# A change to a kernel

A Trainium2 kernel in Tile. Each change is traced through the code before it is run; then its result is given, and at the end why.

## The inputs

From the reference program:

~~~python
D_MODEL = 1024
BATCH = 1
SEQ = 256
DEPTH = 4
N_MIXERS = 3
NORM_EPS = 1e-6
HG_HEADS = 8
HG_DK = D_MODEL // HG_HEADS
HG_DV = D_MODEL // HG_HEADS
HG_HK = HG_HEADS * HG_DK
HG_HV = HG_HEADS * HG_DV
HG_CHUNK = 16
FOX_HEADS = 16
FOX_DH = D_MODEL // FOX_HEADS
FOX_BLOCK = 128
SSM_DI = 2 * D_MODEL
SSM_HEADDIM = 64
SSM_HEADS = SSM_DI // SSM_HEADDIM
SSM_GROUPS = 8
SSM_STATE = 128
SSM_CONV = 4
SSM_CHUNK = 64
SSM_CONV_DIM = SSM_DI + 2 * SSM_GROUPS * SSM_STATE
SSM_IN = 2 * SSM_DI + 2 * SSM_GROUPS * SSM_STATE + SSM_HEADS
PEER_HEADS = 8
PEER_NKEYS = 128
PEER_EXPERTS = PEER_NKEYS * PEER_NKEYS
PEER_DKEY = 256
PEER_HALF = PEER_DKEY // 2
PEER_TOPK = 16
PEER_TOKEN_BLOCK = 128
N_HGRN = (DEPTH + 2) // 3
N_FOX = (DEPTH + 1) // 3
N_SSM = DEPTH // 3
kernel_name = 'hgrn2_fox_ssd_peer_interleaved_trunk'
_drawn_inputs = setup_inputs
def setup_inputs(seed: int = 0) -> dict:
    key = jax.random.key(seed)
    k = jax.random.split(key, 24)
    f32 = jnp.float32
    def nrm(i, shape, scale):
        return jax.random.normal(k[i], shape, f32) * scale
    dsc = D_MODEL ** -0.5
    dt0 = jnp.exp(jax.random.uniform(k[15], (N_SSM, SSM_HEADS), f32, math.log(1e-3), math.log(1e-1)))
    return {
        'x': nrm(0, (BATCH, SEQ, D_MODEL), 1.0),
        'norm_mix': 1.0 + nrm(1, (DEPTH, D_MODEL), 0.02),
        'norm_ffn': 1.0 + nrm(2, (DEPTH, D_MODEL), 0.02),
        'norm_final': 1.0 + nrm(3, (D_MODEL,), 0.02),
        'hgrn_lb_logits': nrm(4, (DEPTH, HG_HK), 0.5),
        'hgrn_w_in': nrm(5, (N_HGRN, D_MODEL, 2 * HG_HK + 2 * HG_HV), dsc),
        'hgrn_gnorm': 1.0 + nrm(6, (N_HGRN, HG_DV), 0.02),
        'hgrn_w_out': nrm(7, (N_HGRN, HG_HV, D_MODEL), HG_HV ** -0.5),
        'fox_w_in': nrm(8, (N_FOX, D_MODEL, 3 * D_MODEL + FOX_HEADS), dsc),
        'fox_b_f': jax.random.uniform(k[9], (N_FOX, FOX_HEADS), f32, 1.0, 6.0),
        'fox_w_out': nrm(10, (N_FOX, D_MODEL, D_MODEL), dsc),
        'ssm_w_in': nrm(11, (N_SSM, D_MODEL, SSM_IN), dsc),
        'ssm_conv_w': nrm(12, (N_SSM, SSM_CONV, SSM_CONV_DIM), SSM_CONV ** -0.5),
        'ssm_conv_b': nrm(13, (N_SSM, SSM_CONV_DIM), 0.02),
        'ssm_dt_bias': dt0 + jnp.log(-jnp.expm1(-dt0)),
        'ssm_a_log': jnp.log(jax.random.uniform(k[14], (N_SSM, SSM_HEADS), f32, 1.0, 16.0)),
        'ssm_d': 1.0 + nrm(16, (N_SSM, SSM_HEADS), 0.1),
        'ssm_gnorm': 1.0 + nrm(17, (N_SSM, SSM_DI), 0.02),
        'ssm_w_out': nrm(18, (N_SSM, SSM_DI, D_MODEL), SSM_DI ** -0.5),
        'peer_w_q': nrm(19, (DEPTH, D_MODEL, PEER_HEADS * PEER_DKEY), dsc),
        'peer_keys': nrm(20, (DEPTH, PEER_HEADS, 2, PEER_NKEYS, PEER_HALF), PEER_HALF ** -0.5),
        'peer_u': nrm(21, (DEPTH, PEER_EXPERTS, D_MODEL), dsc),
        'peer_v': nrm(22, (DEPTH, PEER_EXPERTS, D_MODEL), 0.05),
    }
def setup_inputs(seed=0):
    import zlib
    import numpy as np
    out = dict(_drawn_inputs(seed))
    spreads = {}
    factors = {'norm_ffn': 7.294, 'norm_final': 3.001, 'hgrn_gnorm': 2.963, 'ssm_gnorm': 3.658}
    for name, (base, spread) in spreads.items():
        noise = np.random.default_rng([zlib.crc32(name.encode()), seed]).standard_normal(out[name].shape)
        drawn = base * np.exp(spread * noise) if base else spread * noise
        out[name] = __import__('jax').numpy.asarray(drawn.astype(out[name].dtype))
    for name, factor in factors.items():
        out[name] = (out[name] * factor).astype(out[name].dtype)
    return out
~~~

## The kernel

This version passes the check below. Parts that the changes do not touch are left out, as marked.

~~~python
from contextlib import ExitStack
from itertools import chain
import numpy as np
import concourse.bass as bass
import concourse.tile as tile
from concourse import mybir
from concourse._compat import with_exitstack
F32 = mybir.dt.float32
BF16 = mybir.dt.bfloat16
I32 = mybir.dt.int32
U32 = mybir.dt.uint32
U8 = mybir.dt.uint8
# ... lines 13 to 15 left out
P = 128
T = 256
D = 1024
DC = D // P
DEPTH = 4
EPS = 1e-6
UNIT = 2048
HALF = UNIT // 2
TOPK = 16
NQ = TOPK // 2
NGB = 7
NRAW = 2
STAGES = 2 * DEPTH
KIND = ("hg", "fox", "ssd", "hg")
EARLY = {"hg": (0, 2, 4, 5, 8, 12, 16, 10), "fox": (0, 4, 8, 2, 10, 6, 15), "ssd": (0, 4, 8, 6, 29, 16, 21)}
# ... lines 31 to 39 stand in the diff
CONST = {}
def _constants():
    p = np.arange(P)[:, None]
    f = np.arange(P)[None, :]
    chunk_f = f // 32
    tri = (p <= f)
    tri256 = (p <= np.arange(256)[None, :])
    mid = chunk_f * 32 + 15
# ... lines 48 to 58 left out
    parts = [
        ("rb", np.concatenate(rb, axis=1)),
        ("after", (p > f)),
        ("iota", np.broadcast_to(np.arange(TOPK)[None, :], (P, TOPK))),
# ... lines 63 to 73 left out
def _in_units(w):
# ... lines 75 to 77 left out
    return np.ascontiguousarray(a).reshape((n // 512) * (c // 4), P, UNIT)
def _out_units(w):
# ... lines 80 to 82 left out
    return np.ascontiguousarray(a).reshape((n // 512) * (c // 4), P, UNIT)
# ... lines 84 to 90 left out
UNITS = {}
def _layout(x, norm_mix, norm_ffn, norm_final, hgrn_lb_logits, hgrn_w_in, hgrn_gnorm, hgrn_w_out,
# ... lines 93 to 95 left out
    a["x"] = np.ascontiguousarray(x.reshape(2, P, D))
# ... lines 97 to 99 left out
    for j in range(2):
        a[f"hg{j}"] = np.concatenate([_in_units(cols(hgrn_w_in[j], 2, 3, 0, 1, 4, 5, 6, 7)), _out_units(hgrn_w_out[j])])
    w = fox_w_in[0]
    a["fox"] = np.concatenate([_in_units(cols(w, 4, 5, 0, 2, 1, 3)), _out_units(fox_w_out[0])])
# ... lines 104 to 110 left out
    a["keys"] = np.ascontiguousarray(peer_keys.transpose(0, 4, 1, 2, 3)).reshape(DEPTH, P, UNIT)
    a["uv"] = np.concatenate([peer_u.reshape(-1, D), peer_v.reshape(-1, D)], axis=1)
# ... lines 113 to 124 left out
    a["par"] = np.ascontiguousarray(np.concatenate([q for _, q in parts], axis=1))
# ... lines 126 to 128 left out
         _rows(ssm_a_log[0])], axis=1))
    for name in ("hg0", "fox", "ssm"):
        UNITS[name[:3].rstrip("0")] = a[name].shape[0]
    return a
@with_exitstack
def trunk(ctx: ExitStack, tc: tile.TileContext, d: dict, out: bass.AP):
    nc = tc.nc
    SB = bass.MemoryType.PSUM
# ... lines 137 to 143 stand in the diff
    ncst = sum(n for _, n in CONST.values())
    npar = sum(n for _, n in PARAMS.values())
# ... lines 146 to 152 stand in the diff
    for name, n in sizes:
        at_[name] = arena[:, o_:o_ + n]
        o_ += n
    HB = [at_["h0"], at_["h1"]]
# ... lines 157 to 163 stand in the diff
    S0 = spot[:, 0:HALF].rearrange("p (h c k) -> p h c k", h=4, c=2)
    dve = [0.0]
    class Vector:
        def __getattr__(self, name):
            def f(o, *a, **k):
                dve[0] += 0.17 + 0.00102 * max([o.free_size()] + [i.free_size() for i in a if hasattr(i, "free_size")])
                return getattr(nc.vector, name)(o, *a, **k)
            return f
# ... lines 172 to 187 left out
    after = C("after")
# ... lines 189 to 194 left out
    def mm(o, w, m, start, stop):
        pe[0] += max(0.27, 0.0017 * m.free_size())
        nc.tensor.matmul(o, w, m, start=start, stop=stop)
    def turn(o, i):
        pe[0] += 0.27
        nc.tensor.transpose(o, i, ident)
    lone = [True]
    def hidden(s):
        return HB[(s - 1) % 2 if s else 0][:, 0:D]
    def spare_of(s):
# ... lines 205 to 211 stand in the diff
            assert at[0] <= most, (kind, at[0], most)
            return mix[:, o:o + n]
        return al
    def outer(kind, t):
        at = [0 if t else MIX - len(LATE[kind]) * UNIT]
        most = len(EARLY[kind]) * UNIT if t else MIX
        def al(n):
            o = at[0]
            at[0] += n
            assert at[0] <= most, (kind, at[0], most)
            return mix[:, o:o + n]
        return al
    def place(l, i):
        kind = KIND[l]
        if i in EARLY[kind] and (l or i != EARLY[kind][7]):
            o = EARLY[kind].index(i) * UNIT
        elif i in LATE[kind]:
            o = MIX - (len(LATE[kind]) - LATE[kind].index(i)) * UNIT
        else:
            return None
        return mix[:, o:o + UNIT]
    def bank():
        return psp.tile([P, 512], F32, name="ps")
    stream = []
    places = []
    for l in range(DEPTH):
        nm = ("hg%d" % (l // 3), "fox", "ssm", "hg%d" % (l // 3))[l]
        n = UNITS[KIND[l] if KIND[l] != "ssd" else "ssm"]
        for t in range(2):
            stream += [(nm, i) for i in range(n)]
            stream += [("wq%d" % l, i) for i in range(8)]
# ... lines 243 to 250 stand in the diff
    for u in range(28, len(stream)):
        t, l, i, where = places[u]
        if where is not None and not t:
            k = KIND[l]
            token = ("early" if i in EARLY[k] else "soon" if i in SOON[k] else "next" if i in NEXT[k] else "late"), l
            if token not in asked:
                asked.add(token)
                order.append(token)
# ... lines 259 to 261 left out
    raws = {}
    pos = [0, 0]
    def loads():
        while order:
            u = order[-1]
            if u == "rest":
                nc.sync.dma_start(cst, d["const"])
                nc.sync.dma_start(par, d["par"])
            elif u == "keys":
                nc.sync.dma_start(keys, d["keys"][0].rearrange("p (g k) -> p g k", g=16))
            elif not isinstance(u, int):
                if u not in over:
                    return
            else:
                nm, i = stream[u]
                t, _, _, r = places[u]
                own = r is not None or u in homes
                if r is None and u in homes:
                    r = homes[u]
                    if any(homes.get(v) is r for v in raws):
                        return
                elif r is None and pos[0] < NRAW:
                    pos[0] += 1
                    r = rawp.tile([P, UNIT], F32, name="raw")
                elif r is None:
                    return
# ... lines 288 to 294 stand in the diff
            order.pop()
    def free(what):
        over.add(what)
        loads()
# ... lines 299 to 305 stand in the diff
            pos[0] -= not raws.pop(u)[1]
            loads()
    def project(nm, ub, names):
        for key in names:
            b = pjp.tile([P, 512], F32, name="pj")
            for c in range(DC):
                quarter(nm, lambda w: mm(b, xT[:, c], w, c == 0, c == DC - 1))
                if c == DC - 1:
                    ub[key] = b
                yield
    def out_project(nm, yT, acc):
        n = len(yT)
        for g in range(n // 4):
            for e in range(2):
                if g == 0:
                    acc.append(pjp.tile([P, 512], F32, name="pj"))
                for i in range(4 * g, 4 * g + 4):
                    quarter(nm, lambda w: mm(acc[e], yT[i], w, i == 0, i == n - 1))
                    yield
    deferred = []
    later = deferred.append
    def flush():
        fs = deferred[:]
        deferred.clear()
        for f in fs:
            f()
    def slot(*fs):
        for f in fs:
            f()
        yield
        flush()
        yield
    class Plan:
# ... lines 339 to 345 left out
        def half(self, n, gen, ahead=True):
            for _ in range(2):
# ... lines 348 to 353 left out
        def run(self, most, ahead):
            units = sorted(self.units, key=lambda u: u[0])
            units.reverse()
            for n in range(max(self.slots) + 1):
                ps, fs = self.slots.get(n, ((), ()))
                ps = list(reversed(ps))
# ... lines 360 to 362 left out
                while due(n) or ps:
                    us = ps[-1][0] if ps and not due(n) else 0.86
                    if done and done + us > most:
# ... lines 366 to 370 left out
                    if due(n):
                        units.pop()[2]()
                    else:
                        ps.pop()[1]()
                while due(n + ahead) and units[-1][1] and done + 0.86 <= most:
                    units.pop()[2]()
                    done += 0.86
                yield from slot(lambda: deferred.extend(fs))
    def turned(src, use, n=4):
        b = bank().rearrange("p (c t) -> p c t", c=4)
        for c in range(n):
            turn(b[:, c], src[:, c * P:(c + 1) * P])
        later(lambda: use(b))
    def normed(h, t, acc, row, xn, alone=False):
        st = wk2.tile([P, 4], F32, name="st")
# ... lines 386 to 389 left out
        def add(e):
            if not alone:
                tm(h[:, es[e]], acc[e], h[:, es[e]], op=OP.add)
            elif e:
                vec.tensor_copy(h[:, es[e]], acc[e])
            else:
                nc.scalar.copy(h[:, es[e]], acc[e])
        def square(e):
            act(xn[:, es[e]], src[e], AF.Square, accum_out=st[:, e:e + 1])
        def root():
            if last and t:
                act(r, st[:, 1:2], AF.Sqrt, scale=1.0 / D, bias=st[:, 3:4])
                return
            tm(r, st[:, 0:1], st[:, 1:2], op=OP.add)
            act(r, r, AF.Sqrt, scale=1.0 / D, bias=eps)
        def scale():
            vec.reciprocal(r, r)
            for e in range(2):
                if last and t and e:
                    act(xn[:, es[e]], row[:, es[e]], AF.Copy, scale=r)
                elif last and t:
                    vec.tensor_scalar(xn[:, es[e]], row[:, es[e]], r, None, op0=OP.mult)
                elif last:
# ... lines 413 to 417 left out
        def weighed(q, b):
            c = slice(4 * q, 4 * q + 4)
            tm(xT[:, c], b, weights[:, 8 * row + 4 * q:8 * row + 4 * q + 4].unsqueeze(2).to_broadcast([P, 4, P]), op=OP.mult)
        both = [lambda e=e: square(e) for e in range(2)]
        if last and t:
            both.insert(0, lambda: act(spare, eps, AF.Sqrt))
            for e in range(2):
                both.insert(2 + 2 * e, lambda e=e: tm(row[:, es[e]], src[e], row[:, es[e]], op=OP.mult))
            both.insert(3, lambda: vec.tensor_scalar(st[:, 3:4], st[:, 0:1], 1.0 / D, EPS, op0=OP.mult, op1=OP.add))
        elif acc is not None:
            adds = [lambda e=e: add(e) for e in range(2)]
            if alone:
                yield from slot(lambda: deferred.extend(adds))
            else:
                both = [adds[0], both[0], adds[1], both[1]]
                if lone[0]:
                    both.insert(2, lambda: act(spare, eps, AF.Sqrt))
        yield from slot(lambda: deferred.extend(both))
        for f in (root, scale):
            yield from slot(lambda: later(f))
        if not last:
            yield from slot(*(lambda q=q: turned(xn[:, es[q]], lambda b: weighed(q, b)) for q in range(2)))
    def hgrn(l, t, carry):
        j = l // 3
        al = middle("hg")
        K, S = carry["xn"], al(D)
        al = outer("hg", t)
        LF, SG = al(D), al(D)
        QT = SG.rearrange("p (h t) -> p h t", h=8)
# ... lines 447 to 449 left out
        EI, QM, KM, QX, KX = (al(512).rearrange("p (h n) -> p h n", h=4) for _ in range(5))
        TM = al(512)
        AT = al(D).rearrange("p (h t) -> p h t", h=8)
        V, KD = al(D), al(D)
# ... lines 454 to 456 left out
        ms = wk2.tile([P, 2, 4], F32, name="ms")
# ... lines 458 to 460 left out
        def bounds():
# ... lines 462 to 468 left out
            vec.tensor_reduce(w[:, :, 5:6], w[:, :, 0:4], axis=AX.X, op=OP.add)
            vec.tensor_reduce(w[:, :, 6:7], w[:, :, 1:l + 1], axis=AX.X, op=OP.add)
            vec.reciprocal(w[:, :, 5:6], w[:, :, 5:6])
            tm(w[:, :, 7:8], w[:, :, 6:7], w[:, :, 5:6], op=OP.mult)
            for q in range(2):
                b = bank()
                for k in range(4):
                    mm(b[:, k * P:(k + 1) * P], w[:, q * 4 + k, 7:8].to_broadcast([P, P]), ident, True, True)
                nc.scalar.copy(LB[:, sl[q]], b)
# ... lines 478 to 480 left out
        def forget(g):
            act(K[:, sl[g]], ub.pop("f%d" % g), AF.Sigmoid)
        def bounded(g):
            if j:
                tm(K[:, sl[g]], K[:, sl[g]], OMLB[:, sl[g]], op=OP.mult)
                tm(K[:, sl[g]], K[:, sl[g]], LB[:, sl[g]], op=OP.add)
        def logs():
            act(LF, K, AF.Ln)
        def inputs():
            vec.tensor_scalar(K, K, -1.0, 1.0, op0=OP.mult, op1=OP.add)
        def decay_to_end(g):
            b = bank()
            mm(b, after, LF[:, sl[g]], True, True)
            later(lambda: act(KD[:, sl[g]], b, AF.Exp))
        def decayed(g):
            tm(KD[:, sl[g]], KD[:, sl[g]], K[:, sl[g]], op=OP.mult)
        def queries(g):
            act(TM, ub.pop("q%d" % g), AF.Copy, scale=float(P) ** -0.5)
        def queries_turn(g):
            turned(TM, lambda b: nc.scalar.copy(QT[:, 4 * g:4 * g + 4], b))
        def values(g):
            nc.scalar.copy(V[:, sl[g]], ub.pop("v%d" % g))
        def exponents(q, k):
            o = 0 if t else P
            b = bank()
            mm(b[:, o:], LF[:, (4 * q + k) * P:(4 * q + k + 1) * P], rb[:, o:], True, True)
            later(lambda: act(E4[:, k, o:], b[:, o:], AF.Exp))
            later(lambda: act(EI[:, k], b[:, P:2 * P], AF.Exp, scale=-1.0))
# ... lines 509 to 516 left out
        def queries_factors(q):
            qt = QT[:, q * 4:q * 4 + 4]
# ... lines 519 to 525 left out
        def intra(q):
            ba = bank().rearrange("p (h n) -> p h n", h=4)
            for k in range(4):
                mm(ba[:, k], KM[:, k], QM[:, k], True, True)
                for i, c in ((0, 0), (1, 2)):
                    mm(ba[c * 32:c * 32 + 32, k, c * 32 + 32:c * 32 + 64], KX[:, k, i * 32:i * 32 + 32],
                       QX[:, k, i * 32:i * 32 + 32], True, True)
                mm(ba[0:64, k, 64:128], KX[:, k, 64:128], QX[:, k, 64:128], True, True)
            later(lambda: vec.copy_predicated(AT[:, q * 4:q * 4 + 4], trimask[:, None, :].to_broadcast([P, 4, P]), ba))
        def state(q):
            b = bank()
            for k in range(4):
                hs = slice((q * 4 + k) * P, (q * 4 + k + 1) * P)
                mm(b[:, k * P:(k + 1) * P], KD[:, hs], V[:, hs], True, True)
            later(lambda: nc.scalar.copy(S[:, q * 4:q * 4 + 4], b.rearrange("p (h v) -> p h v", h=4)))
        def heads_out(q):
            b = ob[q] = bank()
            for k in range(4):
                hh = q * 4 + k
                hs = slice(hh * P, (hh + 1) * P)
                o = b[:, k * P:(k + 1) * P]
                mm(o, AT[:, hh], V[:, hs], True, t == 0)
                if t:
                    mm(o, QE[:, hh], S[:, hh], False, True)
            later(lambda: act(TM, b, AF.Square))
        def heads_mean(q):
            vec.tensor_reduce(ms[:, q], TM.rearrange("p (h n) -> p h n", h=4), axis=AX.X, op=OP.add)
            act(ms[:, q], ms[:, q], AF.Sqrt, scale=1.0 / P, bias=eps)
        def heads_scale(q):
            vec.reciprocal(ms[:, q], ms[:, q])
            tm(Y[q].rearrange("p (h n) -> p h n", h=4), ob.pop(q).rearrange("p (h n) -> p h n", h=4),
               ms[:, q].unsqueeze(2).to_broadcast([P, 4, P]), op=OP.mult)
        def gates(g):
            sg, b = SG[:, sl[g]], ub.pop("g%d" % g)
            act(sg, b, AF.Tanh, scale=0.5)
            gate_in[g] = b
        def gated(g):
            sg = SG[:, sl[g]]
            stt(sg, sg, 1.0, gate_in.pop(g), op0=OP.add, op1=OP.mult)
# ... lines 565 to 568 left out
        nm = "hg%d" % j
        if l and not t:
            p.at(14, free, ("soon", l))
        p.halves(range(16), project(nm, ub, ["f0", "f1", "q0", "q1", "v0", "v1", "g0", "g1"]))
# ... lines 573 to 587 left out
        for q in range(2):
# ... lines 589 to 595 left out
            elif t == 0:
# ... lines 597 to 633 left out
    def small_proj(w_, bias, use, mem):
        z, *w = (mem[:, i * 32:i * 32 + 32] for i in range(4))
        wv = w_.rearrange("p (c n) -> p c n", c=DC)
        def first():
            b = bank()
            for c in range(DC):
                mm(b[:, 0:32], xT[:, c], wv[:, c], c == 0, c == DC - 1)
            later(lambda: tm(z, b[:, 0:32], PR(bias), op=OP.add))
        def steps():
            yield from log1p_exp(z, w)
# ... lines 644 to 646 left out
    def fox(l, t, carry):
        al = middle("fox")
# ... lines 649 to 651 left out
        KT, V = [al(D)], [al(D)]
        gmem = al(P)
        al = outer("fox", t)
        if t:
            V.append(al(D))
            KT.append(al(D))
        KT = [k.rearrange("p (b t) -> p b t", b=8) for k in KT]
        QT = al(8 * P).rearrange("p (b t) -> p b t", b=8)
        SC = [al(512).rearrange("p (i s) -> p i s", i=2) for _ in range(4)]
        PT = [al(512).rearrange("p (i s t) -> p i s t", i=2, s=2) for _ in range(2)]
        TM = [al(512) for _ in range(2)]
# ... lines 663 to 665 left out
        def forget(z, w):
            lf = LF[:, t]
            vec.tensor_scalar(lf, z, 0.0, -1.0, op0=OP.min, op1=OP.mult)
            stt(lf, w, 2.0, lf, op0=OP.mult, op1=OP.add)
        gate = small_proj(wf, "bf", forget, gmem)
        def values(g):
            nc.scalar.copy(V[t][:, g * 512:(g + 1) * 512], ub.pop("v%d" % g))
        def queries(g):
            act(TM[0], ub.pop("q%d" % g), AF.Copy, scale=0.125)
        def queries_turn(g):
            turned(TM[0], lambda b: nc.scalar.copy(QT[:, 4 * g:4 * g + 4], b))
        def keys_(g):
            nc.scalar.copy(TM[1], ub.pop("k%d" % g))
        def keys_turn(g):
            turned(TM[1], lambda b: nc.scalar.copy(KT[t][:, 4 * g:4 * g + 4], b))
        def scores(j):
            bs = [bank() for _ in range(2)]
            for i, b in enumerate(bs):
                hh = 2 * j + i
                if t == 0:
                    mm(b[:, 0:P], LF[:, 0, hh:hh + 1].to_broadcast([P, P]), tri, True, False)
                else:
                    mm(b[:, 0:T], LF[:, 0, hh:hh + 1].to_broadcast([P, P]), tri256, True, False)
                    mm(b[:, P:T], LF[:, 1, hh:hh + 1].to_broadcast([P, P]), tri, False, False)
            for i, b in enumerate(bs):
                ps = slice(i * 64, i * 64 + 64)
                for s in range(nk):
                    mm(b[:, s * P:(s + 1) * P], QT[ps, j], KT[s][ps, j], False, s == nk - 1)
            later(lambda: shares(j, bs))
        def shares(j, bs):
            sc = SC[j % 4][:, :, 0:nk * P]
            st = sts[j] = wk2.tile([P, 4], F32, name="fst", bufs=4)
            for i, b in enumerate(bs):
                tm(sc[:, i], b[:, 0:nk * P], neg256[:, T - nk * P:T], op=OP.add)
            vec.tensor_reduce(st[:, 0:2], sc, axis=AX.X, op=OP.max, negate=True)
            for i in range(2):
                act(sc[:, i], sc[:, i], AF.Exp, bias=st[:, i:i + 1], accum_out=st[:, 2 + i:3 + i])
        def scaled(j):
            st, sc = sts.pop(j), SC[j % 4][:, :, 0:nk * P]
            vec.reciprocal(st[:, 2:4], st[:, 2:4])
            for i in range(2):
                vec.tensor_scalar(sc[:, i], sc[:, i], st[:, 2 + i:3 + i], None, op0=OP.mult)
        def scores_turn(j):
            sc = SC[j % 4]
            b = bank().rearrange("p (i s t) -> p i s t", i=2, s=2)
            for i in range(2):
                for s in range(nk):
                    turn(b[:, i, s], sc[:, i, s * P:(s + 1) * P])
            later(lambda: nc.scalar.copy(PT[j % 2][:, :, 0:nk], b[:, :, 0:nk]))
        def out_heads(j):
            b = bank()
            for s in range(nk):
                for i in range(2):
                    hs = slice((2 * j + i) * 64, (2 * j + i + 1) * 64)
                    mm(b[i * 64:i * 64 + 64, 0:P], V[s][:, hs], PT[j % 2][:, i, s], s == 0, s == nk - 1)
            later(lambda: nc.scalar.copy(YT[:, j], b[:, 0:P]))
        p = Plan()
        p.halves(range(12), project("fox", ub, ["v0", "v1", "q0", "k0", "q1", "k1"]))
# ... lines 724 to 732 left out
        for j in range(8):
            n = 9 + j + j // 4
            p.pe(n, scores, j, us=2.5 if t else 1.05)
# ... lines 736 to 738 left out
        gen = out_project("fox", [YT[:, i] for i in range(8)], acc)
        p.halves([16, 17, 21], gen, False)
        p.halves([22], gen)
        yield from p.run(*MOST[2 * l + t])
        carry["acc"] = acc
    def ssd(l, t, carry):
        al = middle("ssd")
# ... lines 746 to 751 left out
        S = al(2 * D)
        al = outer("ssd", t)
# ... lines 754 to 756 left out
        XB = [al(512) for _ in range(2)]
# ... lines 758 to 760 left out
        LM = [al(T).rearrange("p (i s) -> p i s", i=2) for _ in range(3)]
        SM = [al(T).rearrange("p (i s) -> p i s", i=2) for _ in range(2)]
# ... lines 763 to 775 left out
        def steps(z, w):
            vec.tensor_scalar(DT, z, 0.0, None, op0=OP.max)
            stt(DT, w, 2.0, DT, op0=OP.mult, op1=OP.add)
            stt(DA, DT, -1.0, ea, op0=OP.mult, op1=OP.mult)
        gate = small_proj(wdt, "dtb", steps, RR)
        def suffix():
            b = bank()
            mm(b[:, 0:32], tri if t else after, DA, True, True)
            later(lambda: act(suf, b[:, 0:32], AF.Exp))
# ... lines 785 to 791 left out
        def evac(k):
            nc.scalar.copy(UT, ub.pop(k))
        def evac_turn(k):
            u, c = U[k % 2], slice(col(k), col(k) + 4)
            later(lambda: vec.tensor_copy(u[:, :, 0:3], HALO[:, c]))
            turned(UT, lambda b: nc.scalar.copy(u[:, :, 3:131], b))
# ... lines 798 to 804 left out
        def taps(k, half):
            u, dst = U[k % 2], block(k)
            for s in (1, 2, 3):
                for i in (2 * half, 2 * half + 1):
                    b = col(k) + i
                    stt(dst[:, i], u[:, i, 3 - s:131 - s], cw[:, b, 3 - s:4 - s], dst[:, i], op0=OP.mult, op1=OP.add)
            if half:
                act(TH, dst, AF.Tanh)
        def silu(k):
            stt(block(k), TH, 1.0, block(k), op0=OP.add, op1=OP.mult)
        def products(j):
            b = bank().rearrange("p (g s) -> p g s", g=4)
            for i in range(2):
                mm(b[:, i], BT[:, 2 * j + i], CT[:, 2 * j + i], True, True)
            later(lambda: tm(CB, b[:, 0:2], tri[:, None, :].to_broadcast([P, 2, P]), op=OP.mult))
        def steps_of(x, j, w):
            return (x.rearrange("p (h c) -> p h c", h=8), w[:, 8 * j:8 * j + 8].unsqueeze(2).to_broadcast([P, 8, 64]))
        def inputs_turn(j):
            b = bank()
# ... lines 824 to 828 left out
            later(inputs)
        def before(j):
            b = bank()
            for i in range(2):
                g = 2 * j + i
                mm(b[:, i * T:(i + 1) * T], CT[:, g], S[:, g * T:(g + 1) * T], True, True)
# ... lines 835 to 837 left out
            later(use)
        def keys_turn(j):
            b = bank().rearrange("p (g s) -> p g s", g=4)
            for i in range(2):
                turn(b[:, i], BT[:, 2 * j + i])
            later(lambda: nc.scalar.copy(BK, b[:, 0:2]))
# ... lines 844 to 846 left out
        def state(j):
            b = bank()
            for i in range(2):
                mm(b[:, i * T:(i + 1) * T], BK[:, i], XB[j % 2][:, i * T:(i + 1) * T], True, True)
            later(lambda: nc.scalar.copy(S[:, j * 512:(j + 1) * 512], b))
# ... lines 852 to 854 left out
        def decay(q):
            b = bank().rearrange("p (i s) -> p i s", i=4)
            for i in range(2):
                mm(b[:, i], SM[q % 2][:, i], tri, True, True)
            later(lambda: act(LM[q % 3], b[:, 0:2], AF.Exp))
# ... lines 860 to 862 left out
        def head_out(q):
            b = bank()
            o = (q % 4) * P
            if t:
                mm(b[:, 0:P], YB[:, o:o + P], ident, True, False)
            for i in range(2):
                mm(b[i * 64:i * 64 + 64, 0:P], XB[q // 4 % 2][:, o + i * 64:o + i * 64 + 64], LM[q % 3][:, i], t == 0, True)
            later(lambda: stt(XT[:, q], XT[:, q], sd[:, q:q + 1], b[:, 0:P], op0=OP.mult, op1=OP.add))
        def gates(g):
            b = gate_in[g] = ub.pop("z%d" % g)
            act(Z[g], b, AF.Tanh, scale=0.5)
        def gates_times(g):
            stt(Z[g], Z[g], 1.0, gate_in.pop(g), op0=OP.add, op1=OP.mult)
        def gates_turn(g):
            y = XT[:, 4 * g:4 * g + 4]
            turned(Z[g], lambda b: stt(y, y, 0.5, b, op0=OP.mult, op1=OP.mult))
            later(lambda: act(SQ, y, AF.Square))
        def group_norm(g):
            b = sums[g] = bank()[:, 0:T]
            for i in range(2):
                for k in range(2):
                    mm(b[:, i * P:(i + 1) * P], C("mean128").to_broadcast([P, P]), SQ[:, 2 * i + k], k == 0, k == 1)
        def group_root(g):
            act(RR, sums.pop(g), AF.Sqrt, scale=0.5, bias=eps)
# ... lines 887 to 892 left out
        ins = [n for n in range(11) for _ in range(2)] + [11, 12, 13, 14, 15, 16, 17, 17, 18, 18]
# ... lines 894 to 922 left out
        for q, n in enumerate(heads):
# ... lines 924 to 931 left out
        for j, n in enumerate([24, 26, 29, 31]):
            p.pe(n, gates_turn, j)
            p.pe(n + 1, group_norm, j)
            p.at(n + 1, group_root, j)
            p.at(n + 2, group_scale, j)
        gen2 = out_project("ssm", [XT[:, i] for i in range(16)], acc)
        for n in range(62, 78):
            p.half(n // 2, gen2, False)
        yield from p.run(*MOST[2 * l + t])
# ... lines 941 to 947 stand in the diff
        QB = spare_of(s)[:, 0:512]
        QT = spare_of(s)[:, 512:D].rearrange("p (g t) -> p g t", g=4)
        def evac(g):
            nc.scalar.copy(QB, ub.pop(g))
        due = []
        def turns(g):
# ... lines 954 to 974 stand in the diff
                for c in range(2 * hh, 2 * hh + 2):
                    o = slice(c * P, c * P + P)
                    for k in range(DC):
# ... lines 978 to 988 stand in the diff
            yield from alone()
        p = Plan()
        gs = range(0 if s else 1, 4)
        p.halves(range(2 * len(gs)), project("wq%d" % l, ub, gs))
        for i, g in enumerate(gs):
            p.at(2 * i + 1, evac, g)
            p.pe(2 * i + 2, turns, g)
            p.pe(2 * i + 3, score, g, us=1.05)
        for n, _ in enumerate(p.run(*MOST[s])):
# ... lines 998 to 1000 left out
    def top16(chains):
        for k in range(2):
            r = slice(8 * k, 8 * k + 8)
            for dv, di, src in chains:
                vec.max(dv[:, r], src)
            yield
            for dv, di, src in chains:
                vec.max_index(di[:, r], dv[:, r], src)
            yield
            if k == 0:
                for dv, di, src in chains:
# ... lines 1012 to 1019 stand in the diff
            return
        yield from top16([(sv[:, c], si[:, c], raw(s, hh)[:, c]) for c in range(2)])
        vec.tensor_copy(sf, si)
        over_tops.add((s, hh))
    def route(s, hh):
        l = s // 2
# ... lines 1026 to 1032 stand in the diff
        cs = cs.rearrange("p (a b) -> p a b", a=TOPK)
        ix = wk2.tile([P, 2, NQ], I32, name="ix", bufs=4)
        gs = wk2.tile([P, 2, 2, NQ], F32, name="gs", bufs=4)
        gt = wk2.tile([P, 4], F32, name="gt")
        ig = wk2.tile([P, 2, TOPK], F32, name="ig", bufs=1)
        m, z, r = (gt[:, i:i + 1] for i in range(3))
        igv = ig.rearrange("p c (q j) -> p c q j", j=2)
        places = [(slice(j * 64, j * 64 + 64), g, slice(g * 64, g * 64 + 64), j) for g in range(2) for j in range(2)]
        def sums(n):
            o = cs[:, 0:n, 0:n] if n == TOPK else cs.rearrange("p a b -> p (a b)")[:, 0:n * n].rearrange("p (a b) -> p a b", a=n)
            tm(o, sv[:, 0, 0:n].unsqueeze(2).to_broadcast([P, n, n]), sv[:, 1, 0:n][:, None, :].to_broadcast([P, n, n]),
               op=OP.add)
            return o.rearrange("p a b -> p (a b)")
        def parts(k, bits):
            vec.tensor_scalar(ab[:, 0, k], ti[:, k], bits, None, op0=OP.logical_shift_right)
            vec.tensor_scalar(ab[:, 1, k], ti[:, k], 2 ** bits - 1, None, op0=OP.bitwise_and)
            vec.tensor_copy(af[:, :, k], ab[:, :, k])
        def chosen(k, n):
            w = k.stop - k.start
            e = eq[:, :, 0:w, 0:n]
            tm(e, C("iota")[:, None, None, 0:n].to_broadcast([P, 2, w, n]), af[:, :, k].unsqueeze(3).to_broadcast([P, 2, w, n]),
               op=OP.is_equal)
            yield
            tm(e, e, sf[:, :, None, 0:n].to_broadcast([P, 2, w, n]), op=OP.mult)
            yield
            vec.tensor_reduce(af[:, :, k], e, axis=AX.X, op=OP.add)
            vec.tensor_scalar(ig[:, 0, k], af[:, 0, k], float(P), float(l * P * P), op0=OP.mult, op1=OP.add)
            tm(ig[:, 0, k], ig[:, 0, k], af[:, 1, k], op=OP.add)
# ... lines 1061 to 1067 stand in the diff
                vec.max_index(di[:, a], dv[:, a], src)
            few = sums(8)
            vec.tensor_copy(sf[:, :, a], si[:, :, a])
            vec.max(ts[:, a], few)
            vec.max_index(ti[:, a], ts[:, a], few)
            parts(a, 3)
            yield from chosen(a, 8)
            for o, g, i, j in places:
                vec.tensor_copy(ix[o, g, 0:4], igv[i, 0, 0:4, j])
            got[s, hh] = ix, gs, 4
            yield
            for dv, di, src in sides:
                vec.match_replace(src, dv[:, a], src, -3.0e38)
            for dv, di, src in sides:
# ... lines 1082 to 1087 stand in the diff
            vec.max(ts[:, b], many)
            vec.max_index(ti[:, b], ts[:, b], many)
            vec.tensor_scalar(m, ts[:, 0:1], -1.0, None, op0=OP.mult)
            act(ig[:, 1], ts, AF.Exp, bias=m, accum_out=z)
            parts(b, 4)
            yield from chosen(b, TOPK)
            for o, g, i, j in places:
                vec.tensor_copy(ix[o, g, 4:8], igv[i, 0, 4:8, j])
            vec.reciprocal(r, z)
            vec.tensor_scalar(ig[:, 1], ig[:, 1], r, None, op0=OP.mult)
            for o, g, i, j in places:
                vec.tensor_copy(gs[o, g, 1], igv[i, 1, :, j])
        else:
            every = sums(TOPK)
            yield
            yield from top16([(ts, ti, every)])
            parts(slice(0, TOPK), 4)
# ... lines 1105 to 1107 left out
            yield from chosen(slice(0, TOPK), TOPK)
            vec.reciprocal(r, z)
            vec.tensor_scalar(ig[:, 1], ig[:, 1], r, None, op0=OP.mult)
            yield
            for o, g, i, j in places:
                vec.tensor_copy(gs[o, g], igv[i, :, :, j])
            vec.tensor_copy(ix, gs[:, :, 0])
        got[s, hh] = ix, gs, NQ
    heads = [(s, hh) for s in range(STAGES) for hh in range(8)]
    cur = [None, None]
    jobs = []
# ... lines 1119 to 1130 stand in the diff
        while n > 0 and (cur[0] or jobs):
            if cur[0] is None:
                f, s, hh = jobs[-1]
                if f is tops_of and (s, hh) not in scored or f is route and routed[0] >= limit:
                    return
                jobs.pop()
                cur[0] = f(s, hh)
                cur[1] = f
            if next(cur[0], cur) is cur:
                cur[0] = None
                routed[0] += cur[1] is route
            n -= 1
    def repeated():
# ... lines 1144 to 1150 stand in the diff
                todo.append((XR[:, g, e * 512:(e + 1) * 512], b))
        return todo
    pairs = [(s, hh, q) for s, hh in heads for q in range(NQ)]
    acts = {}
    accs = {}
    sent = [0]
    LAST = 2 * NQ * 8 * (STAGES - 1)
    END = [GB[(LAST + k) % NGB] for k in range(NGB)] + [mix[:, o:o + 2 * D] for o in range(3 * D, MIX - 2 * D + 1, 2 * D)]
# ... lines 1159 to 1161 left out
        (s, hh, q), g = pairs[n // 2], n % 2
        nc.gpsimd.indirect_dma_start(buffer(n), None, d["uv"],
                                     bass.IndirectOffsetOnAxis(ap=got[s, hh][0][:, g, q:q + 1], axis=0))
    def known(i):
        s, hh, _ = pairs[i]
# ... lines 1167 to 1175 left out
    def dot(i, g):
        if g == 0:
            acts[i] = wk2.tile([P, 2, 2], F32, name="dots", bufs=4)
        u = buffer(2 * i + g)[:, 0:D]
        stt(u, u, 1.0, XR[:, g], op0=OP.mult, op1=OP.mult, accum_out=acts[i][:, 0, g:g + 1])
    def warm(n, b, x):
        for _ in range(n):
            nc.tensor.matmul(b, x[:, 0:P], x[:, 0:512], start=True, stop=True)
    def begin(s):
        accs[s] = [accp.tile([P, 512], F32, name="acc") for _ in range(2)]
# ... lines 1186 to 1188 left out
    def gated_diagonals(i):
        s, hh, q = pairs[i]
        dg = diags[i] = wk2.tile([P, 2, 64], F32, name="dg", bufs=3)
        for g in range(2):
            act(dg[:, g], m64, AF.Copy, scale=got[s, hh][1][:, g, 1, q:q + 1])
    def spread(i):
        s, hh, q = pairs[i]
        a = acts.pop(i)
# ... lines 1197 to 1199 left out
        dg = diags.pop(i)
# ... lines 1201 to 1204 left out
        if i == len(pairs) - 1:
            warm(3, bank(), cst)
        for e in range(2):
            for g in range(2):
                v = buffer(2 * i + g)[:, D + e * 512:D + (e + 1) * 512]
# ... lines 1210 to 1213 left out
    mixers = {"hg": hgrn, "fox": fox, "ssd": ssd}
    def ready(s, acc):
        l, t = s // 2, s % 2
        h, xn = hidden(s), spare_of(s)[:, 0:D]
        carry = {"xn": xn}
        if not t and KIND[l] != "hg":
            al = middle(KIND[l])
            for name, n in {"fox": (("wf", T), ("wide", 2 * T)), "ssd": (("wdt", T), ("taps", 192))}[KIND[l]]:
                nc.sync.dma_start(al(n), d[name])
        yield from normed(h, t, acc, l, xn, alone=True)
        if s and t == 0:
            nc.sync.dma_start(keys, d["keys"][l].rearrange("p (g k) -> p g k", g=16))
        yield from mixers[KIND[l]](l, t, carry)
        if t and l + 1 < DEPTH:
            free(("early", l + 1))
        elif l and not t:
            free(("late", l))
        norm = normed(h, t, carry["acc"], DEPTH + l, xn)
        if lone[0]:
            for _ in range(2):
# ... lines 1234 to 1240 left out
            for _ in range(5):
                yield next(norm)
            deferred.extend(copies)
        yield from norm
        yield from queries(s)
        if t and l + 1 < DEPTH:
            free(("next", l + 1))
    def side(s):
        if s + 1 < STAGES:
            yield from ready(s + 1, accs.pop(s - 1) if s else None)
        else:
            nc.sync.dma_start(mix[:, 0:D], d["last"].to_broadcast([P, D]))
            yield from normed(hidden(s + 1), 0, accs.pop(s - 1), mix[:, 0:D], mix[:, D:2 * D], alone=True)
# ... lines 1254 to 1261 left out
    for _ in range(2):
        next(first)
    loads()
    for _ in range(6):
        next(first)
    nc.vector.tensor_copy(trimask, tri)
    tm(m64, ident[:, 0:64], ident[:, 64:P], op=OP.add)
    while (0, 0) not in scored:
# ... lines 1270 to 1273 left out
    for o, b in repeated():
        nc.scalar.copy(o, b)
# ... lines 1276 to 1279 left out
    while (0, 1) not in scored:
        next(first)
    next(first)
    for s in range(STAGES):
        work = side(s) if s else chain(first, side(0))
        state = {"open": False, "done": False, "pe": 0.0, "dve": 0.0, "cost": 0.0, "slot": 0}
        def products_(force=False):
            state["slot"] += 1
            if state["done"] or not (force or state["cost"] < SIDE[s] * state["slot"] / SPAN):
# ... lines 1289 to 1301 left out
        for i in range(64 * s, 64 * s + 64):
# ... lines 1303 to 1305 left out
            if end:
                for o, b in x[:2]:
                    nc.scalar.copy(o, b)
            elif new:
# ... lines 1310 to 1313 left out
            if end:
                (_, b), (o, c) = x[2:]
                nc.scalar.copy(x[2][0], b)
# ... lines 1317 to 1334 left out
        for _ in work:
            pass
    for _ in normed(None, 1, accs.pop(STAGES - 1), mix[:, 0:D], mix[:, 2 * D:3 * D]):
        pass
def kernel(**inputs):
    import concourse.bacc as bacc
    from concourse.bass_utils import run_bass_kernel_spmd
    arrays = _layout(**{k: np.asarray(v) for k, v in inputs.items()})
    nc = bacc.Bacc("TRN2", target_bir_lowering=False, num_devices=1, dynamic_dma_scratch_size=2048)
    aps = {k: nc.dram_tensor("in_" + k, a.shape, mybir.dt.from_np(a.dtype), kind="ExternalInput").ap()
           for k, a in arrays.items()}
    out = nc.dram_tensor("out_0", (T, D), F32, kind="ExternalOutput").ap()
# ... lines 1347 to 1349 left out
    return r.results[0]["out_0"].reshape(1, T, D)
~~~

## The check

Each version is built for the chip and then run in the instruction-level simulator with its race detector on. The run must end, and the outputs must be finite and agree with the reference within bounds. A version can fail by a data race, a semaphore race, a deadlock, NaN or inf, wrong values, a read of memory that it has not written, or a refusal by the build. The simulator fills memory that was never written with NaN and refuses most reads of bytes that still belong to an earlier tile. Tile gives a tile its slot at its first write; tiles of one tag take their slots in the order in which the code first writes them, while other ready work may be reordered; a deadlock over slots is found when the kernel is built. The race detector takes semaphore waits and drains, with what follows from them, as order. Queue order serves between TensorE's matmuls and transposes, except in the row-tile case below; on another engine it does not order a compute instruction's write after an earlier compute instruction's read, whatever the distance. It also counts as data races, when nothing orders them, two engines on one PSUM bank and 32-partition quadrant, reads included; two matmuls from different row tiles of one tiling mode into one bank and quadrant; and two Pool instructions in which different Q7 cores both read or both write the same 16 partitions, the cores being counted from each operand's start partition. A wait on an engine's compute instruction covers its earlier compute instructions. Most reads of SBUF or PSUM bytes last written under another tensor's name are refused, padding included.

## Change 1, to the kernel above

~~~diff
--- before.py
+++ after.py
@@ -31,9 +31,10 @@
 LATE = {"hg": (25, 19, 21, 23, 27), "fox": (17, 19, 21, 12, 14), "ssd": (33, 35, 37, 39, 26)}
 SOON = {"hg": (19, 21), "fox": (), "ssd": ()}
 NEXT = {"hg": (), "fox": (12, 14), "ssd": (26,)}
+TORN = {"hg": 26, "fox": 22, "ssd": 36}
 MIDDLE = {"hg": D, "fox": 64 + 2 * D + P + T + 2 * T, "ssd": 64 + 192 + 32 + 2 * D + 96 + T + T}
 TURN = 8 * 131
-MIX = max((len(EARLY[k]) + len(LATE[k])) * UNIT + MIDDLE[k] for k in MIDDLE)
+MIX = max((len(EARLY[k]) + len(LATE[k])) * UNIT + HALF + MIDDLE[k] for k in MIDDLE)
 SIDE = (100, 100, 100, 100, 100, 100, 100, 1.8)
 SPAN = 56
 MOST = ((3.6, 2), (3.5, 2), (2.8, 2), (3.4, 2), (99, 0), (99, 0), (2.8, 2), (2.8, 2))
@@ -137,7 +138,8 @@
     cpool = ctx.enter_context(tc.tile_pool(name="c", bufs=1))
     rawp = ctx.enter_context(tc.tile_pool(name="raw", bufs=NRAW))
     wk2 = ctx.enter_context(tc.tile_pool(name="wk2", bufs=2))
-    psp = ctx.enter_context(tc.tile_pool(name="ps", bufs=4, space=SB))
+    psp = ctx.enter_context(tc.tile_pool(name="ps", bufs=3, space=SB))
+    scp = ctx.enter_context(tc.tile_pool(name="sc", bufs=1, space=SB))
     pjp = ctx.enter_context(tc.tile_pool(name="pj", bufs=2, space=SB))
     accp = ctx.enter_context(tc.tile_pool(name="acc", bufs=2, space=SB))
     ctx.enter_context(tc.manual_schedule())
@@ -146,7 +148,7 @@
     cst = cpool.tile([P, ncst], F32, name="cst")
     par = cpool.tile([P, npar], F32, name="par")
     fst = cpool.tile([P, P + 8 * 2 * DEPTH], F32, name="fst")
-    sizes = (("h0", TURN), ("h1", TURN), ("xT", D), ("XR", 2 * D), ("keys", UNIT), ("SS", 1024), ("mix", MIX),
+    sizes = (("h0", TURN), ("h1", TURN), ("xT", D), ("XR", 2 * D), ("keys", UNIT), ("mix", MIX),
              ("gb", NGB * 2 * D))
     arena = cpool.tile([P, sum(n for _, n in sizes)], F32, name="arena")
     at_, o_ = {}, 0
@@ -157,7 +159,6 @@
     xT = at_["xT"].rearrange("p (c t) -> p c t", c=DC)
     XR = at_["XR"].rearrange("p (g n) -> p g n", g=2)
     keys = at_["keys"].rearrange("p (g k) -> p g k", g=16)
-    SS = at_["SS"].rearrange("p (h c k) -> p h c k", h=4, c=2)
     GB = [at_["gb"][:, i * 2 * D:(i + 1) * 2 * D] for i in range(NGB)]
     mix = at_["mix"]
     spot = mix[:, 7 * UNIT:8 * UNIT]
@@ -205,7 +206,7 @@
         return HB[s % 2 if s else 1]
     def middle(kind):
         at = [len(EARLY[kind]) * UNIT]
-        most = MIX - len(LATE[kind]) * UNIT
+        most = MIX - len(LATE[kind]) * UNIT - HALF
         def al(n):
             o = at[0]
             at[0] += n
@@ -243,8 +244,13 @@
             places += [(t, l, i, place(l, i)) for i in range(n + 8)]
     homes = {1: GB[0], 3: GB[1], 6: GB[2], 7: GB[3], 9: GB[5], 10: GB[6], 11: GB[0], 13: at_["XR"], 17: GB[1],
              18: GB[2], 20: GB[3], 22: GB[6]}
-    split = [EARLY["hg"][7], UNITS["hg"] + 8 + EARLY["hg"][7]]
-    rest = spot[:, HALF:UNIT]
+    split = {}
+    for u, (t, l, i, _) in enumerate(places):
+        o = MIX - len(LATE[KIND[l]]) * UNIT
+        if i == TORN[KIND[l]]:
+            split[u] = mix[:, o - HALF:o]
+        elif not l and i == EARLY["hg"][7]:
+            split[u] = spot[:, HALF:UNIT]
     order = [0, 1, 2, "rest", 3, 4, 5, 6, 7, 8, 9, 10, 11, 12, 13, 14, 15, 16, 17, 18, 20, 22, "keys", "factors", 19, 21,
              24, "heads", 23, 25, "states", 26, 27]
     asked = {("early", 0), ("soon", 0), ("late", 0), ("next", 0)}
@@ -288,7 +294,7 @@
                 if u in split:
                     nc.sync.dma_start(r[:, 0:HALF], d[nm][i][:, 0:HALF])
                     if not t:
-                        nc.sync.dma_start(rest, d[nm][i][:, HALF:UNIT])
+                        nc.sync.dma_start(split[u], d[nm][i][:, HALF:UNIT])
                 elif not t or places[u][3] is None:
                     nc.sync.dma_start(r, d[nm][i])
                 raws[u] = r, own
@@ -299,7 +305,7 @@
     def quarter(nm, use):
         u, k = divmod(pos[1], 4)
         assert stream[u][0] == nm, (stream[u], nm)
-        w = rest[:, (k - 2) * 512:(k - 1) * 512] if u in split and k > 1 else raws[u][0][:, k * 512:(k + 1) * 512]
+        w = split[u][:, (k - 2) * 512:(k - 1) * 512] if u in split and k > 1 else raws[u][0][:, k * 512:(k + 1) * 512]
         use(w)
         pos[1] += 1
         if k == 3:
@@ -941,7 +947,10 @@
         carry["acc"] = acc
     scored, got, routed, tops, over_tops = set(), {}, [0], {}, set()
     def raw(s, hh):
-        return (S0 if s == 0 and hh > 3 else SS)[:, hh % 4]
+        return S0[:, hh % 4] if s == 0 and hh > 3 else marks[s, hh // 2][:, hh % 2]
+    marks = {}
+    def scores(s, g):
+        marks[s, g] = scp.tile([P, 512], F32, name="sc").rearrange("p (h c k) -> p h c k", h=2, c=2)
     def queries(s):
         l = s // 2
         ub = {}
@@ -954,21 +963,27 @@
             turned(QB, lambda b: nc.scalar.copy(QT, b))
             due.append(g)
         def free_for(g):
-            r, h = (s - 1, 2 * g + 4) if g < 2 else (s, 2 * g - 4)
-            return not s or all((r, h + i) in over_tops for i in range(2))
+            r, h = (s, 2 * g - 2) if g else (s - 1, 6)
+            return not s and g > 1 or all((r, h + i) in over_tops for i in range(2))
         def score(g):
             assert free_for(g), (s, g)
             due.clear()
+            if s or g < 2:
+                scores(s, g)
+                for i in range(4):
+                    mm(marks[s, g][:, i // 2, i % 2], QT[:, i], keys[:, 4 * g + i], True, True)
+                scored.update((s, 2 * g + i) for i in range(2))
+                return
             b = bank()
             for i in range(4):
                 mm(b[:, i * P:(i + 1) * P], QT[:, i], keys[:, 4 * g + i], True, True)
             def use():
-                to = SS if s or g < 2 else S0
-                nc.scalar.copy(to[:, 2 * (g % 2):2 * (g % 2) + 2], b.rearrange("p (h c k) -> p h c k", h=2, c=2))
+                nc.scalar.copy(S0[:, 2 * (g % 2):2 * (g % 2) + 2], b.rearrange("p (h c k) -> p h c k", h=2, c=2))
                 scored.update((s, 2 * g + i) for i in range(2))
             later(use)
         def alone():
             b = pjp.tile([P, 512], F32, name="pj")
+            scores(s, 0)
             ws = [raws[pos[1] // 4 + i][0].rearrange("p (k n) -> p k n", k=4) for i in range(2)]
             for hh in range(2):
                 e = slice(hh * 256, hh * 256 + 256)
@@ -978,11 +993,10 @@
                         mm(b[:, o], ws[k // 4][:, k % 4, o], xT[:, k], k == 0, k == DC - 1)
                 yield from slot(lambda: later(lambda: nc.scalar.copy(
                     QT[:, 2 * hh:2 * hh + 2], b[:, e].rearrange("p (c t) -> p c t", c=2))))
-                sb = bank()
                 for i in range(2):
-                    mm(sb[:, i * P:(i + 1) * P], QT[:, 2 * hh + i], keys[:, 2 * hh + i], True, True)
-                yield from slot(lambda: later(lambda: nc.scalar.copy(SS[:, hh], sb[:, 0:256].rearrange("p (c k) -> p c k", c=2))))
+                    mm(raw(s, hh)[:, i], QT[:, 2 * hh + i], keys[:, 2 * hh + i], True, True)
                 scored.add((s, hh))
+                yield
             for _ in range(8):
                 quarter("wq%d" % l, lambda w: None)
         if not s:
@@ -1012,8 +1026,8 @@
                     vec.match_replace(src, dv[:, r], src, -3.0e38)
                 yield
     def tops_of(s, hh):
-        sv = wk2.tile([P, 2, TOPK], F32, name="sv", bufs=4)
-        sf = wk2.tile([P, 2, TOPK], F32, name="sf", bufs=4)
+        sv = wk2.tile([P, 2, TOPK], F32, name="sv", bufs=6)
+        sf = wk2.tile([P, 2, TOPK], BF16, name="sf", bufs=6)
         si = wk2.tile([P, 2, TOPK], U32, name="si", bufs=1)
         tops[s, hh] = sv, sf, si
         if (s, hh) == (0, 0):
@@ -1026,7 +1040,7 @@
         sv, sf, si = tops.pop((s, hh))
         ts = wk2.tile([P, TOPK], F32, name="ts", bufs=1)
         ti = wk2.tile([P, TOPK], U32, name="ti", bufs=1)
-        ab = wk2.tile([P, 2, TOPK], U32, name="ab", bufs=1)
+        ab = wk2.tile([P, 2, TOPK], U32, name="si", bufs=1)
         af = wk2.tile([P, 2, TOPK], F32, name="af", bufs=1)
         cs = wk2.tile([P, TOPK * TOPK], F32, name="cs", bufs=1)
         eq = cs.bitcast(BF16).rearrange("p (c k j) -> p c k j", c=2, k=TOPK)
@@ -1061,7 +1075,7 @@
             yield
         if (s, hh) == (0, 0):
             a, b = slice(0, 8), slice(8, 16)
-            sides = [(sv[:, c], si[:, c], SS[:, hh, c]) for c in range(2)]
+            sides = [(sv[:, c], si[:, c], raw(s, hh)[:, c]) for c in range(2)]
             for dv, di, src in sides:
                 vec.max(dv[:, a], src)
             for dv, di, src in sides:
@@ -1082,6 +1096,7 @@
                 vec.max(dv[:, b], src)
             for dv, di, src in sides:
                 vec.max_index(di[:, b], dv[:, b], src)
+            over_tops.add((s, hh))
             vec.tensor_copy(sf[:, :, b], si[:, :, b])
             many = sums(TOPK)
             vec.match_replace(many, ts[:, a], many, -3.0e38)
@@ -1119,12 +1134,12 @@
     for s_ in range(STAGES):
         todo = [(f, s_, hh) for hh in range(8) for f in (tops_of, route)]
         if s_:
-            fs = [tops_of] * 4 + [route] * 4
-            hs = [0, 1, 2, 3, 0, 1, 2, 3]
+            fs = [tops_of] * 6 + [route] * 6
+            hs = [0, 1, 2, 3, 4, 5] * 2
             if KIND[s_ // 2] != "ssd":
-                fs.insert(2, fs.pop(4))
-                hs.insert(2, hs.pop(4))
-            todo[0:8] = [(f, s_, hh) for f, hh in zip(fs, hs)]
+                fs.insert(2, fs.pop(6))
+                hs.insert(2, hs.pop(6))
+            todo[0:12] = [(f, s_, hh) for f, hh in zip(fs, hs)]
         jobs += todo
     jobs.reverse()
     def route_steps(n, limit):
@@ -1144,7 +1159,7 @@
         todo = []
         for g in range(2):
             for e in range(2):
-                b = bank()
+                b = bank() if g + e < 2 else pjp.tile([P, 512], F32, name="pj")
                 for c in range(4):
                     for j in range(2):
                         mm(b[j * 64:j * 64 + 64, c * P:(c + 1) * P], xT[:, 4 * e + c, g * 64:g * 64 + 64], ident, True, True)
~~~

### Trace

1. The diff in order, without judgement.
 - `TORN`, and `MIX` with `+ HALF`: a 1024-column strip in `mix` under the late units.
 - Pools: `ps` goes from 4 to 3 PSUM buffers; the new pool `sc` has 1.
 - `sizes`: `SS` (1024 columns) leaves the arena, and its view goes.
 - `middle`: the limit drops by HALF.
 - `split` becomes a dict of destinations; `loads` and `quarter` use `split[u]`.
 - `raw`, `marks`, `scores`: scores live in PSUM tag `sc`, except S0 for stage 0, heads 4 to 7.
 - `free_for`, `score`, `alone`: the order of reuse changes, and the copies into `SS` go.
 - `tops_of`: `sv` and `sf` get 6 buffers, and `sf` becomes BF16.
 - `route`: `ab` takes the name `si`, `bufs=1`.
 - `(0, 0)` branch: `raw(s, hh)` as source, and a new `over_tops.add`.
 - Job order: six `tops_of`, then six `route`.
 - `repeated`: the fourth bank comes from `pj`.

2. Space. PSUM: 3 + 1 + 2 + 2 = 8 banks, the eight that the Trainium skill's PSUM page gives. `MIX` before: hg 13·2048 + 1024 = 27648, fox 24576 + 3008 = 27584, ssd 24576 + 2944 = 27520. After: 28672, so +1024 columns against `SS`'s −1024, net 0. Small tiles: `sv` +2·128 = +256 B; `sf` 6·64 − 4·128 = −128 B; the separate `ab` tag −128 B. Net 0 bytes.

3. Torn units. Could the strip `mix[:, o - HALF:o]` overlap `middle`? For hg, o = 28672 − 10240 = 18432, so the strip is 17408 to 18432; `most` is 17408 and the middle runs from 16384 to 17408. For fox the middle ends at 14336 + 3008 = 17344, and for ssd at 17280. Both stop below the strip. The `outer` limits are unchanged: with t=0 it starts at o, and with t=1 it stops at the early end. The `if not t` load leaves the strip in place for the second stage of the layer. No overlap follows from the printed lines.

4. Scores in PSUM. The readers of `raw` are `vec.max`, `vec.max_index` and `vec.match_replace`, each with one PSUM tensor and `dv` in SBUF, and `match_replace` writes fp32. VectorE may do all of that. The writers are the four `mm` in `score` or `alone`, each `True, True` on its own 128 columns, so a cleared written-bit damages no open sum. Each tile is fully written before its second head is read: `alone` adds `(s, hh)` to `scored` after that head's two matmuls. `alone` writes head 1 into the bank that VectorE may be reading for head 0, but both are accesses to one tile, and Tile orders same-bank accesses of two engines.

5. Reuse of the single `sc` slot. For s=0, g=1, `free_for` asks for `(0, 0)` and `(0, 1)` in `over_tops`. The new `over_tops.add((s, hh))` in the `(0, 0)` branch supplies the first, after the second `max_index`. For g=3 it asks for heads 4 and 5; for s>0, g=0 it asks for heads 6 and 7 of the stage before. Six leading `tops_of` jobs suit that. The lines that wait on `due` are left out; the assertion in `score` would stop a premature reuse.

6. Three `ps` banks. Fox's `scores` takes two, and `scores_turn` and `out_heads` one each, perhaps within one slot. Is a fourth first write stuck? It waits for an evacuation such as `nc.scalar.copy(YT[:, j], b[:, 0:P])`, which needs only finished matmuls and is on another engine, so TensorE stalls and resumes. `repeated` takes three `ps` tiles and one `pj`; at its first call `alone` still holds one `pj` tile, and the other slot's earlier occupant was a mixer sum read by `add`. The call sites in later stages are left out and carry no verdict.

7. Dtypes. `sf` holds indices up to 127, exact in BF16; `eq` is already BF16, and the reduction writes the fp32 `af`. No low-precision accumulation results.

8. The shared tag. `si` and `ab` are both `name="si", bufs=1`, so there is one slot. For an ordinary head, `tops_of` writes `si` through `top16` and ends with `vec.tensor_copy(sf, si)`; `route` then writes `ab` in `parts`. `si` is not touched again, and the next `tops_of` follows the whole `route` because `cur` holds one job. For s=1 six `tops_of` run, each ending its `si`, then the routes. That is a plain rotation.

9. Head (0, 0) is different: `tops_of` stops at `if (s, hh) == (0, 0):` ... `return`, so `si` is first written inside `route`. The printed order on VectorE is:
 - `vec.max_index(di[:, a], dv[:, a], src)`, twice: `si` takes the only slot.
 - `vec.tensor_copy(sf[:, :, a], si[:, :, a])`.
 - `parts(a, 3)`: `vec.tensor_scalar(ab[:, 0, k], ti[:, k], bits, ...)` is the first write of `ab`, which needs that slot.
 - `match_replace`, `vec.max`, then `vec.max_index(di[:, b], dv[:, b], src)`: `si` is written again.
 - `vec.tensor_copy(sf[:, :, b], si[:, :, b])`: the last read of `si`.
 - `parts(b, 4)`: `ab` is written again.
 The lives of the two tiles cross.

10. Can the crossing resolve? `si` is released only after its last accessor, the copy into `sf[:, :, b]`. The first write of `ab` waits for that release, yet it stands ahead of that copy in the same VectorE stream, so an in-order VectorE waits for an instruction behind itself. Before the change `ab` had its own tag and slot, so no such wait existed. Could the second `max_index` be moved ahead? By data it depends on `raw`, `dv` and `match_replace`, not on `ab`, so a free scheduler could hoist it. The kernel enters `tc.manual_schedule()`, and its explicit slots and deferrals rest on the written order; the Trainium skill's PSUM page also calls VectorE's queue strict FIFO. With the written order kept, the cycle closes. Its only exit is a reordering that this mode appears to exclude.

11. Weighing. The strips, the PSUM total, the score reads and the BF16 indices close. The 3-bank pool and the `pj` borrow remain possible stalls whose later sites are left out. The crossing of `si` and `ab` in `route(0, 0)` is met first, in the very first routing, and holds on every run that keeps program order. It would be found as a slot deadlock at the build. The forecast is deadlock, with a remainder for a scheduler that hoists the independent `si` work.

Verdict before the run: it deadlocks (chance of passing: 17 in 100).

### Result

The version deadlocked.

~~~text
DeadlockException: Deadlock detected!
Tile si_470 (needed by I-485, InstTensorScalarPtr from kernel.py::171) is waiting for a slot of tag 'si' (without tag= or offset=, a tile's tag is its name) of pool 'wk2' (bufs=1); all of that tag's slots are held by si_467.
Tile raw_711 (needed by I-712, InstDMACopy from kernel.py::299) is waiting for a slot of tag 'raw' (without tag= or offset=, a tile's tag is its name) of pool 'raw' (bufs=2); all of that tag's slots are held by raw_362, raw_419.
If the tiles on a line above must be live at the same time, raise bufs= for their tag or give some of them another tag.
  line 1362, in kernel: with tile.TileContext(nc) as tc:
~~~

## Trying a fix

Steps 9 and 10 found this: `si_467` holds the one `si` slot until the copy into `sf[:, :, b]`, while `si_470`, which is `ab`, needs it first at I-485 in `parts(a, 3)`. The `raw_711` wait is likely downstream. Short, uncrossed lives cost no bytes.

~~~diff
--- before.py
+++ after.py
@@ -1041,5 +1041,4 @@
         ts = wk2.tile([P, TOPK], F32, name="ts", bufs=1)
         ti = wk2.tile([P, TOPK], U32, name="ti", bufs=1)
-        ab = wk2.tile([P, 2, TOPK], U32, name="si", bufs=1)
         af = wk2.tile([P, 2, TOPK], F32, name="af", bufs=1)
         cs = wk2.tile([P, TOPK * TOPK], F32, name="cs", bufs=1)
@@ -1059,4 +1058,5 @@
             return o.rearrange("p a b -> p (a b)")
         def parts(k, bits):
+            ab = wk2.tile([P, 2, TOPK], U32, name="si", bufs=1)
             vec.tensor_scalar(ab[:, 0, k], ti[:, k], bits, None, op0=OP.logical_shift_right)
             vec.tensor_scalar(ab[:, 1, k], ti[:, k], 2 ** bits - 1, None, op0=OP.bitwise_and)
@@ -1095,6 +1095,7 @@
             for dv, di, src in sides:
                 vec.max(dv[:, b], src)
-            for dv, di, src in sides:
-                vec.max_index(di[:, b], dv[:, b], src)
+            si = wk2.tile([P, 2, TOPK], U32, name="si", bufs=1)
+            for c, (dv, _, src) in enumerate(sides):
+                vec.max_index(si[:, c, b], dv[:, b], src)
             over_tops.add((s, hh))
             vec.tensor_copy(sf[:, :, b], si[:, :, b])
~~~

In `route(0, 0)` the slot now passes through four tiles: first `si`, first `ab`, second `si`, second `ab`. Each is last read before the next is written, and only written slices are read. Other heads keep one `si` and one `ab`. The space total is unchanged. The remaining risk is a second fault behind this early one, chiefly the three `ps` banks or the `pj` loan in `repeated`, whose callers are partly left out. Chance of passing: 77 in 100.

The patched version passed the check.

The run confirms that giving `si` and `ab` short successive lives under one tag cures the fault, and that the three `ps` banks and the `pj` loan do not deadlock; the patched version was not run on a chip. The two parts of the patch, `ab` made inside `parts` and the second `si` tile, were not tested apart. The shared tag and its space total are kept, and all accesses stay on VectorE, so no overlap between engines is given up.

## Why change 1 failed

The deciding rule is the stated slot rule together with the written order that `tc.manual_schedule()` keeps on VectorE: a tile gets its slot at its first write, in written order within its tag, a held slot must first be released by its holder's last access, and here that access stands behind the waiting first write on the same engine. Before the change `ab` had its own name, so its own tag and slot, and the crossed lives in `route(0, 0)` did no harm.

On a chip. The build stops while the instructions are being ordered, so no program exists and nothing reaches a chip.

The trace in hindsight. The outcome was reached by the real cause. Steps 9 and 10 decided it; step 10 rested on a guess about `tc.manual_schedule()`, and the result shows that nothing hoisted the second `max_index`.

Step 1's "six `tops_of`, then six `route`" and step 8's "For s=1 six `tops_of` run" are false: s=1 is of kind hg, so `fs.insert(2, fs.pop(6))` gives two `tops_of`, one `route`, four `tops_of`, five `route`. Step 5's "Six leading `tops_of` jobs" is false for the same reason; it fits only the ssd stages. Step 5's "For g=3 it asks for heads 4 and 5" fails at s=0, where `not s and g > 1` asks nothing. Step 1's "the limit drops by HALF" is true of the expression only: `MIX` rises by HALF too, so `most` in `middle` stays 17408. Step 3's "The `outer` limits are unchanged" is likewise true of the expressions only: with t=0 both the start and the limit of `outer` rise by 1024 columns with `MIX`. Its finding of no overlap stands, since it uses the new values.

The space sums recount correctly. Steps 5 and 6 left doubts on unprinted lines; the patched version keeps the three `ps` banks and the `pj` borrow, so neither deadlocks.

To carry over. When two tiles are merged under one tag with `bufs=1`, trace every special-case path on which the first is read or written again after the second's first write; here only head (0, 0) crossed the two lives.
